# A change to a kernel

A Trainium2 kernel in raw Bass. Each change is traced through the code before it is run; then its result is given, and at the end why.

## The inputs

From the reference program:

~~~python
D_MODEL = 2048
BATCH = 1
SEQ = 512
DEPTH = 1
DEC_BATCH = 8
DEC_SEQ = 1
PAST_LEN = 2048
PAGE_SIZE = 128
D_ATT = D_MODEL // 2
D_LRU = D_MODEL - D_ATT
HEAD_DIM = 128
N_ATT_HEADS = D_ATT // HEAD_DIM
N_LRU_BLOCKS = 8
LRU_BLOCK = D_LRU // N_LRU_BLOCKS
CONV_W = 4
LRU_C = 8.0
D_FF = 4 * D_MODEL
Q_BLOCK = 128
D_IN_COLS = 3 * D_ATT + N_ATT_HEADS + 2 * D_LRU
EPS = 1e-6
NEG_INF = -1e30
kernel_name = 'hymba_rglru_fox_decode_step'
~~~

The reference program's inputs, by name, type and shape:

~~~text
x_prompt: float32 [1, 512, 2048]
x_sample: float32 [8, 1, 2048]
cache_k: float32 [1, 160, 128, 8, 128]
cache_v: float32 [1, 160, 128, 8, 128]
cache_logf: float32 [1, 160, 128, 8]
state_conv: float32 [1, 8, 3, 1024]
state_h: float32 [1, 8, 1024]
page_table: int32 [8, 16]
g_mix: float32 [1, 2048]
w_in: float32 [1, 2048, 5128]
b_f: float32 [1, 8]
w_conv: float32 [1, 4, 1024]
b_conv: float32 [1, 1024]
w_gate_a: float32 [1, 8, 128, 128]
b_gate_a: float32 [1, 1024]
w_gate_x: float32 [1, 8, 128, 128]
b_gate_x: float32 [1, 1024]
lru_lambda: float32 [1, 1024]
g_att_out: float32 [1, 1024]
g_lru_out: float32 [1, 1024]
w_out: float32 [1, 2048, 2048]
g_ffn: float32 [1, 2048]
w_up: float32 [1, 2048, 8192]
w_down: float32 [1, 8192, 2048]
g_final: float32 [2048]
~~~

## The kernel

This version passes the check below. Parts that the changes do not touch are left out, as marked.

~~~python
from contextlib import ExitStack
import concourse.bass as bass
from concourse import mybir
F32 = mybir.dt.float32
F32R = mybir.dt.float32r
I32 = mybir.dt.int32
U32 = mybir.dt.uint32
ALU = mybir.AluOpType
ACT = mybir.ActivationFunctionType
AX = mybir.AxisListType
P = 128
EPS = 1e-6
NEG = -1e30
LRU_C = 8.0
def hymba_step(nc, x_prompt, x_sample, cache_k, cache_v, cache_logf, state_conv, state_h, page_table,
# ... lines 16 to 19 left out
    SEQ, D = x_prompt.shape[1], x_prompt.shape[2]
    NB = x_sample.shape[0]
    T = SEQ + NB
    HT = T // 2
    HB = SEQ - HT
    KD = D // P
    NH, HD = cache_k.shape[3], cache_k.shape[4]
    DA = NH * HD
    NL = (D - DA) // P
# ... lines 29 to 31 left out
    TT = SEQ // P
    SCALE = float(HD) ** -0.5
    CH = 8
# ... lines 35 to 40 left out
    w_in_v = w_in[0].rearrange("(k p) c -> p k c", p=P)
# ... lines 42 to 46 left out
    COL_F, COL_X, COL_G = 3 * DA, 3 * DA + NH, 3 * DA + NH + NL * P
    U_Q, U_L = 0, NH
    U_O = U_L + 4 * NH
    U_F = U_O + KD
    U_A = U_O + CH
    T_F = U_O + 2 * KD
    KB = KD // 2
# ... lines 54 to 56 left out
    SLOT = tuple(i % 3 for i in range(UPS)) + (2, 0, 1, 2, 1, 0, 1, 2)
# ... lines 58 to 63 left out
    R_CONV, R_BCONV = 0, CW * NL
    R_BA, R_BX, R_LAM = R_BCONV + NL, R_BCONV + 2 * NL, R_BCONV + 3 * NL
    R_GATT, R_GLRU = R_LAM + NL, R_LAM + 2 * NL
    R_GMIX = R_GLRU + NL
    R_GFFN, R_GFIN = R_GMIX + KD, R_GMIX + 2 * KD
    assert R_GFIN + KD == P
    xT_spill = nc.dram_tensor("xT_spill", [P, KD, T], F32, kind="Internal").ap()
    with ExitStack() as ctx:
        def sb(name, shape, dt=F32, scope=ctx):
# ... lines 73 to 75 left out
        PS = ctx.enter_context(nc.psum_tensor("PS", [P, 8, 512], F32))
# ... lines 77 to 81 left out
        A = sb("A", [P, KD, T])
        RAW = sb("RAW", [P, 2, 2048])
# ... lines 84 to 90 left out
        WH = [sb(f"WH{s}", [P, 2048], F32R) for s in (1, 0)][::-1]
        WL = [sb(f"WL{s}", [P, 2048], F32R) for s in (1, 0)][::-1]
        ident_r = sb("ident_r", [P, P], F32R)
        ident = ident_r[:, :].bitcast(F32)
        ones = sb("ones", [P, P])
        PRM = sb("PRM", [P, P])
        first_scope, mix_scope, ffn_scope, x_scope = ExitStack(), ExitStack(), ExitStack(), ExitStack()
        XH = sb("XH", [P, KD, T], F32R, x_scope)
        XLF = sb("XLF", [P, KD, T], scope=tmp_scope)
        tmp_scope.close()
        XL = sb("XL", [P, KD, T], F32R, x_scope)
# ... lines 102 to 116 left out
        PRW = sb("PRW", [P, P], scope=first_scope)
# ... lines 118 to 120 left out
        RS0 = sb("RS0", [P, T], scope=first_scope)
# ... lines 122 to 125 left out
        FW = sb("FW", [P, KD, NH], scope=first_scope)
# ... lines 127 to 172 left out
        NMS = sb("NMS", [P, TT], scope=mix_scope)
        SUMS = sb("SUMS", [P, TT], scope=mix_scope)
# ... lines 175 to 180 left out
        SSL, SSA, RSL, RSA, NMEAN, TA, TB = (kr[:, n * T:(n + 1) * T] for n in range(7))
# ... lines 182 to 205 left out
        RING_H, RING_L = ([W[0][:, 1024:2048], W[1][:, 0:1024], W[0][:, 0:1024]] for W in (WH, WL))
        RB = [RAW[:, 1 - b // 2, 1024 * (b % 2):1024 * (b % 2 + 1)] for b in range(4)] + [t[:, :] for t in TMP]
        x_scope.close()
        YT = sb("YT", [P, TT, D])
        YS = sb("YS", [NB, D])
        raw_full = [sem(f"raw_full{s}") for s in range(2)]
        hi_done, lo_done = sem("hi_done"), sem("lo_done")
        part_hi, part_lo = sem("part_hi"), sem("part_lo")
        tile_done = sem("tile_done")
        tile_out = [sem(f"tile_out{s}") for s in range(2)]
        consts_ready, table_in, xs_in = sem("consts_ready"), sem("table_in"), sem("xs_in")
        x_in = [sem(f"x_in{j}") for j in range(TT)]
        table_t = sem("table_t")
        x_t, x_ready = sem("x_t"), [sem(f"x_ready{s}") for s in range(2)]
        xs_t, xs_ready = sem("xs_t"), sem("xs_ready")
# ... lines 221 to 224 left out
        xn_passed, nsq_ready, nsq_used, queries_saved = sem("xn_passed"), sem("nsq_ready"), sem("nsq_used"), sem("queries_saved")
        sample_hi, sample_lo, sample_ss = sem("sample_hi"), sem("sample_lo"), sem("sample_ss")
        xr_full, xr_used, x_final = [sem(f"xr_full{s}") for s in range(NXR)], sem("xr_used"), sem("x_final")
        xn_ready, xh_ready, xl_ready = sem("xn_ready"), sem("xh_ready"), sem("xl_ready")
# ... lines 229 to 234 left out
        logf_out = sem("logf_out")
# ... lines 236 to 253 left out
        tail_t, tail_ready, tail_rows, tail_out = sem("tail_t"), sem("tail_ready"), sem("tail_rows"), sem("tail_out")
# ... lines 255 to 260 left out
        f_sum, f_hi, f_lo, up_done, down_done = sem("f_sum"), sem("f_hi"), sem("f_lo"), sem("up_done"), sem("down_done")
        c_first, scaled_done, combined_done = sem("c_first"), sem("scaled_done"), sem("combined_done")
        d_out = [sem(f"d_out{g}") for g in range(2)]
        yn_ready, y_t, yt_ready, ys_ready, y_out = (
            sem("yn_ready"), sem("y_t"), [sem(f"yt_ready{s}") for s in range(2)], [sem(f"ys_ready{s}") for s in range(2)],
            sem("y_out"))
# ... lines 267 to 274 left out
        OUT_ORDER = [out_tile(u, m) for u in range(NH) for m in range(2)]
# ... lines 276 to 318 left out
            return 10 + i - UPS if i >= UPS else 5 * (i // PROD) + {0: 0, 3: 3, 6: 4}[i % PROD]
# ... lines 320 to 325 stand in the diff
        def split_tile(e):
# ... lines 327 to 331 left out
        QUARTERS = ((0, 0), (1, 1), (0, 1), (1, 0))
# ... lines 333 to 339 stand in the diff
        P_AT = [0, 128, 384, 768]
# ... lines 341 to 354 left out
        def _(sp):
# ... lines 356 to 361 left out
            def load_part(slot, src, part):
                raw = RAW[:, slot, :].rearrange("p (k c) -> p k c", c=src.shape[2])
                n = src.shape[1] // 2
                ks = slice(part * n, (part + 1) * n)
                sp.dma_start(raw[:, ks, :], src[:, ks, :]).then_inc(raw_full[slot], 16)
            def cols(view, c):
                return view[:, :, bass.ds(c, P)]
            rows = [(w_conv[0], R_CONV), (b_conv, R_BCONV), (b_gate_a, R_BA), (b_gate_x, R_BX), (lru_lambda, R_LAM),
# ... lines 370 to 395 stand in the diff
            sp.wait_ge(ss0_clear, 1)
            sp.dma_start(BF[0:NH, :], b_f.rearrange("a h -> h a")).then_inc(setup_in, 16)
            load_unit(3, 0, cols(w_in_v, 3 * P))
# ... lines 399 to 412 left out
            def out_cols(u):
                rows = slice(NH, KD) if u < CH else slice(0, NH)
                c = P * out_tile(u % CH, 0)
                return w_out_v[:, rows, c:c + 2 * P]
            def step(i, head, prev, nxt, older=True):
# ... lines 418 to 421 left out
                for q in range(4):
# ... lines 423 to 426 left out
                    if head:
                        src = [lambda: cols(w_in_v, COL_X + P * i), lambda: cols(w_in_v, COL_G + P * i),
# ... lines 429 to 490 left out
            def block(c, pos, src, after):
                b = LOADS[pos]
                sp.wait_ge(*after)
                src = src()
# ... lines 495 to 499 left out
            def up_block(c, j, r, after):
                ks, m = ((slice(0, KB), 0), (slice(0, KB), 1), (slice(KB, KD), 1), (slice(KB, KD), 0), (slice(KB, KD), 1))[r]
# ... lines 502 to 522 left out
            with sp.Fori(1, NC) as c:
# ... lines 524 to 533 stand in the diff
            sp.wait_ge(v_out, NH * 16)
        @block.gpsimd
        def _(pool):
            pool.memset(ident[:, :], 0.0).then_inc(consts_ready, 1)
# ... lines 538 to 540 left out
            pool.affine_select(out=ident_r[:, :], in_=ident_r[:, :], compare_op=ALU.not_equal, fill=1.0, base=0,
# ... lines 542 to 561 stand in the diff
            pool.affine_select(out=low[:, :], in_=ones[:, :], compare_op=ALU.is_gt, fill=0.0, base=0,
# ... lines 563 to 578 left out
            def square_sum(n):
# ... lines 580 to 582 left out
                dst, w = (SSL, T) if n < NH else (SSA, SEQ)
# ... lines 584 to 642 left out
        def _(act):
            def split_hi(n, half, tiles=None, peeled=False):
                slot, w = at(n, half)
                act.wait_ge(raw_full[slot], 32 * (w + 1))
                if not peeled:
                    act.wait_ge(tile_done, 2 * w + slot - 1 if tiles is None else tiles)
                nc.scalar.activation(WH[slot][:, :], RAW[:, slot, :], ACT.Copy).then_inc(hi_done, 1)
# ... lines 650 to 657 left out
            def head_hi(k):
                nc.scalar.activation(XH[:, k, 0:T if k >= NH else SEQ], A[:, k, 0:T if k >= NH else SEQ], ACT.Copy,
                                     scale=PRM[:, R_GATT + k:R_GATT + k + 1]).then_inc(xh_ready, 1)
            def head_square(n):
# ... lines 662 to 665 left out
                nc.scalar.activation(NSQ[n % 2][:, 0:w], A[:, k, 0:w], ACT.Square).then_inc(nsq_ready, 1)
# ... lines 667 to 673 stand in the diff
                nc.scalar.activation(A[:, k, :].rearrange("p (c t) -> p c t", c=2), pair_view(slot), ACT.Copy)\
                    .then_inc(tile_out[slot], 1)
# ... lines 676 to 679 left out
            def x_out(j, c):
                act.wait_ge(x_t, 4 * j + c + 1)
                nc.scalar.activation(x_rows(j, c), PS[:, x_bank(j, c), :].rearrange("p (k t) -> p k t", k=4), ACT.Copy)\
                    .then_inc(x_ready[0], 1)
            def square_rows(j):
                act.wait_ge(x_in[j], 16)
# ... lines 686 to 697 stand in the diff
# ... lines 698 to 702 left out
# ... lines 703 to 754 stand in the diff
            query_out(U_Q + 5, 0, 5)
# ... lines 756 to 764 left out
            nc.scalar.activation(FT[:, :, :], PS[:, 6, 0:TT * NH].rearrange("p (j h) -> p j h", j=TT), ACT.Copy,
                                 scale=-1.0 / SCALE).then_inc(cum_ready, 1)
# ... lines 767 to 820 left out
            def step(i, head, prev, older=True, final=False):
# ... lines 822 to 863 left out
                if head:
# ... lines 865 to 873 left out
                    for tr, tok, ready, stored, bank, dst in ((ktr_ps, ktok, ktok_ready, k_out, 5, new_k_p),
                                                              (vtr_ps, vtok[:, :, :], vtok_ready, v_out, 6, new_v_p)):
                        act.wait_ge(tr, i + 1)
                        if prev:
                            act.wait_ge(stored, 16 * i)
                        nc.scalar.activation(tok, PS[:, bank, :].rearrange("p (j d) -> p j d", j=TT), ACT.Copy)\
                            .then_inc(ready, 1)
                        act.wait_ge(ready, i + 1)
# ... lines 882 to 888 stand in the diff
                    slot = tile_wait(U_L + 3, 2 * i)
                    nc.scalar.activation(PT[:, T:2 * T].rearrange("p (a t) -> p a t", a=2), pair_view(slot),
                                         ACT.Gelu_apprx_tanh).then_inc(tile_out[slot], 1)
# ... lines 892 to 1040 left out
            def y_rows(k):
                act.wait_ge(y_t, k + 3)
                nc.scalar.activation(YT[:, :, k * P:(k + 1) * P], PS[:, 4 + k % 2, :].rearrange("p (j f) -> p j f", j=TT), ACT.Copy)\
                    .then_inc(yt_ready[k % 2], 1)
            def ys_rows(k):
                bank = 6 + k % 4 // 2
                act.wait_ge(y_t, k + 4)
                nc.scalar.activation(YS[:, k * P:(k + 2) * P], PS[0:NB, bank, 0:2 * P], ACT.Copy).then_inc(ys_ready[bank - 6], 1)
            def y_split(e):
                t, h = split_tile(e)
                act.wait_ge(y_t, E0 + 2 + e + 1)
# ... lines 1052 to 1057 stand in the diff
                nc.scalar.activation(YS[:, t * P:(t + 2) * P], PS[0:NB, bank, 0:2 * P], ACT.Copy).then_inc(ys_ready[bank - 6], 1)
            def square_split(e):
# ... lines 1060 to 1062 left out
                nc.scalar.activation(SQ[:, e % 2, half[h]], A[:, t, half[h]], ACT.Square).then_inc(acc_sq, 1)
                act.wait_ge(y_t, E0 + e + 1)
# ... lines 1065 to 1094 left out
            y_split(4)
            square_split(7)
            ys_split(E0)
# ... lines 1098 to 1103 stand in the diff
            act.wait_ge(inverse_done, 3)
            nc.scalar.activation(YT[:, 3, 0:D // 2], YT[:, 3, 0:D // 2], ACT.Copy, scale=RK[:, 3:4]).then_inc(y_scaled[0], 1)
            act.wait_ge(y_scaled[0], 1)
            act.dma_start(y_prompt[0, 3 * P:4 * P, 0:D // 2], YT[:, 3, 0:D // 2]).then_inc(y_out, 16)
            nc.scalar.activation(YS[:, :], YS[:, :], ACT.Copy, scale=RK[0:NB, TT:TT + 1]).then_inc(y_scaled[0], 1)
            act.wait_ge(y_scaled[0], 2)
            act.dma_start(y_sample[:, 0, :], YS[:, :]).then_inc(y_out, 16)
        @block.vector
        def _(dve):
# ... lines 1113 to 1130 left out
            def inverse_root(g, y, m, banks, tiles):
                dve.wait_ge(root_ready, g)
                V.tensor_scalar(m.rearrange("p (a t) -> p a t", a=2), PS[:, banks:banks + 2, 0:HT], 1.0 / (P * tiles), EPS,
# ... lines 1134 to 1140 stand in the diff
            V.memset(BF[:, :], 0.0)
            V.memset(MS0[:, :], 1.0).then_inc(ss0_clear, 1)
            V.memset(PS[:, 4:6, :], 0.0)
# ... lines 1144 to 1161 stand in the diff
                                           ALU.mult, ALU.mult).then_inc(xn_ready, 1)
# ... lines 1163 to 1185 stand in the diff
            inverse(RK0[:, :], MS0[:, :]).then_inc(inverse_done, 1)
            dve.wait_ge(inverse_done, 1)
# ... lines 1188 to 1199 stand in the diff
            V.tensor_tensor(YH[:, :].rearrange("p (a t) -> p a t", a=2), PS[:, 4:6, 0:HT],
                            RS0[:, :].rearrange("p (a t) -> p a t", a=2), ALU.mult)
            for n in range(2):
                V.tensor_tensor(SEL[:, n, :], ident[:, 2 * VQ * n:2 * VQ * n + NH], ident[:, 2 * VQ * n + VQ:2 * VQ * n + VQ + NH], ALU.add)
# ... lines 1204 to 1241 left out
                .then_inc(state_ready, 1)
# ... lines 1243 to 1249 stand in the diff
            dve.wait_ge(gather_in, 32)
# ... lines 1251 to 1503 left out
            def add_heads(u):
                for m, tmp_t in enumerate((TA, TB)):
                    slot = tile_wait(U_O + KD + 2 * u + m, 0)
                    V.tensor_tensor(tmp_t.rearrange("p (c t) -> p c t", c=2), pair_view(slot), RSA.rearrange("p (c t) -> p c t", c=2),
                                    ALU.mult).then_inc(tile_out[slot], 1)
                    dve.drain()
                    k = out_tile(u, m)
# ... lines 1511 to 1517 stand in the diff
            split_lo(U_A, 0)
# ... lines 1519 to 1712 left out
            def y_rows(k):
                dve.wait_ge(y_t, k + 3)
                V.tensor_copy(YT[:, :, k * P:(k + 1) * P], PS[:, 5, :].rearrange("p (j f) -> p j f", j=TT)).then_inc(yt_ready[1], 1)
            def y_split(e):
                t, h = split_tile(e)
                dve.wait_ge(y_t, E0 + 2 + e + 1)
                V.tensor_copy(YT[:, 2 * h:2 * h + 2, t * P:(t + 1) * P],
                              PS[:, 5, 2 * P * h:2 * P * (h + 1)].rearrange("p (j f) -> p j f", j=2)).then_inc(yt_ready[1], 1)
# ... lines 1721 to 1724 left out
            def scaled_rows(j, cols):
                V.tensor_scalar(YT[:, j, cols], YT[:, j, cols], RK[:, j:j + 1], None, ALU.mult).then_inc(y_scaled[1], 1)
# ... lines 1727 to 1757 left out
            y_split(5)
            add_split(7)
            scaled_rows(1, left)
            scaled_rows(1, right)
# ... lines 1762 to 1774 stand in the diff
        def _(pe):
            mm = nc.tensor.matmul
            def products(xh, xl, wh, wl, dsts, kts, insert={}, first=True, last=True, ready=None, used=None):
                for n, k in enumerate(kts):
                    if ready and n in ready:
                        pe.wait_ge(*ready[n])
                    for x in (xh, xl):
                        for c in range(2):
                            mm(dsts[c], wh(k), x[:, k, c * HT:(c + 1) * HT], start=first and n == 0 and x is xh, stop=False)
                    for f in insert.get(2 * n, ()):
                        f()
                    for c in range(2):
                        ins = mm(dsts[c], wl(k), xh[:, k, c * HT:(c + 1) * HT], start=False, stop=last and n == len(kts) - 1)
                    if used and n < KD - 1:
                        ins.then_inc(used, 1)
                    if n < len(kts) - 1:
                        for f in insert.get(2 * n + 1, ()):
                            f()
                return ins
            def unit(n, half, tile, tile_half, insert={}, kts=range(KD), first=True, last=True, ready=None, halves=False, used=None):
# ... lines 1795 to 1801 stand in the diff
                        pe.wait_ge(lo_done, 2 * w + slot + 1)
                    if not (isinstance(tw, int) and tw == 0):
                        pe.wait_ge(tile_out[pair], tw)
                ins = products(XH, XL, lambda k: WH[slot][:, k * P:(k + 1) * P], lambda k: WL[slot][:, k * P:(k + 1) * P],
                               [PS[:, 2 * pair + c, 0:HT] for c in range(2)], kts, insert, first, last, ready, used)
                if last:
                    ins.then_inc(tile_done, 1)
                for f in insert.get(2 * KD - 1, ()):
                    f()
                return ins
            def out_products(u, m, kts, insert={}, ready=None):
                slot, _ = at(U_O + u, 0)
                pair, tw = at(U_O + 2 * u + m, 0)
                k0 = NH if u < CH else 0
                if kts[0] == k0:
                    pe.wait_ge(tile_out[pair], tw)
                last = kts[-1] == k0 + NH - 1
                ins = products(XH, XL, lambda k: WH[slot][:, (2 * (k - k0) + m) * P:(2 * (k - k0) + m + 1) * P],
                               lambda k: WL[slot][:, (2 * (k - k0) + m) * P:(2 * (k - k0) + m + 1) * P],
                               [PS[:, 2 * pair + c, 0:HT] for c in range(2)], kts, insert, kts[0] == k0, last, ready)
                if last:
                    ins.then_inc(tile_done, 1)
            def out_unit(u, insert={}):
                slot, w = at(U_O + u, 0)
                k0 = NH if u < CH else 0
# ... lines 1827 to 1847 stand in the diff
                    ins = mm(PS[:, banks + c, 0:HT], ones[:, :], total[:, c * HT:(c + 1) * HT], start=True, stop=True)
                ins.then_inc(ss_done, 1)
            tr = nc.tensor.transpose
            pe.wait_ge(consts_ready, 5)
            for n in range(20):
                tr(PS[:, 7, 0:P], ident[:, :], ident[:, :])
            pe.wait_ge(xs_in, 16)
# ... lines 1855 to 1879 stand in the diff
                           start=k < 4, stop=k >= KD - 4, skip_group_check=True)
            def norm_rows():
                pe.wait_ge(dg_ready, 1)
                mm(PS[:, 7, :], ones[:, :], DG[:, :, :].rearrange("p j k -> p (j k)"), start=True, stop=True)
                mm(PS[:, 6, KD * NB:(KD + 1) * NB], ones[0:NB, :], DGS[:, :], start=True, stop=True).then_inc(rs0_ps, 1)
# ... lines 1885 to 1893 left out
            def forget_rows():
                pe.wait_ge(yh_ready, 1)
                for j in range(TT):
# ... lines 1897 to 1907 stand in the diff
                ins = tr(PS[:, 4 + h // 4, (h % 4) * P:(h % 4 + 1) * P], LG[:, :, h], ident[:, :])
# ... lines 1909 to 2031 left out
            def step(i, head, prev, older=True, final=False):
# ... lines 2033 to 2088 left out
                for q in range(4):
                    insert = {n: places(q, n) for n in range(2 * KD)}
                    if final and q == 3:
# ... lines 2092 to 2094 left out
                        unit(U_L + q, 2 * i, U_L + q, 2 * i, {n - KD: f for n, f in insert.items() if n >= KD},
                             kts=range(0, NH), first=False)
# ... lines 2097 to 2116 left out
            slot, w = at(U_O, 0)
# ... lines 2118 to 2124 stand in the diff
                    values(last_b - 1, 14, 2)
# ... lines 2126 to 2132 left out
            out_unit(4, {3: [lambda: values(last_b, 8, NVS)], 13: [last_states], 25: [merge_sums], 29: [lambda: values(last_b, 12, NVS)]})
# ... lines 2134 to 2140 stand in the diff
            def residual_sums():
                pe.wait_ge(acc_used, KD + 2)
                pe.wait_ge(ms_read, 2)
                for c in range(2):
                    ins = mm(PS[:, 4 + c, 0:HT], ones[:, :], ACC[:, c * HT:(c + 1) * HT], start=True, stop=True)
# ... lines 2146 to 2152 stand in the diff
            OPERAND = ((XH[:, 0:KB, FIRST], XL[:, 0:KB, FIRST]), (TH[0], TL[0]), (TH[1], TL[1]),
                       (XH[:, KB:KD, FIRST], XL[:, KB:KD, FIRST]), (XH[:, 0:KB, SECOND], XL[:, 0:KB, SECOND]),
                       (XH[:, KB:KD, SECOND], XL[:, KB:KD, SECOND]), (TH[2], TL[2]))
            BANK = (0, 1, 2, 0, 2, 1, 2)
            def up_pair(c, j):
                n = pair_count(c, j)
                for q in range(PROD):
                    i = PROD * j + q
                    xh, xl = OPERAND[q]
                    wh, wl = RING_H[SLOT[i]], RING_L[SLOT[i]]
# ... lines 2163 to 2228 left out
            def y_rows(j, n):
                bank = 6 + n // 2
                if j == 0 and n == 0:
                    pe.wait_ge(d_out[1], KD // 2 * (NC - 1) + 2)
                pe.wait_ge(yn_ready, 4 * j + n + 1)
                if not (isinstance(j, int) and 4 * j + n < 2):
                    pe.wait_ge(yt_ready[n % 2], 2 * j + n // 2)
                if n % 2 == 0 and not (isinstance(j, int) and j == 0):
                    pe.wait_ge(ys_ready[bank - 6], j)
                tr(PS[0:NB, bank, (n % 2) * P:(n % 2 + 1) * P], GA[:, n % 2, SEQ:T], ident[:, :])
                for t in range(TT):
                    ins = tr(PS[:, 4 + n % 2, t * P:(t + 1) * P], GA[:, n % 2, t * P:(t + 1) * P], ident[:, :])
                ins.then_inc(y_t, 1)
# ... lines 2242 to 2256 left out
            for kts in ([0, 1], [2], [3]):
                for k in kts:
                    hidden_wait(c, k)
                for m in range(2):
                    ins = down_tile(c, 0, m, 2 + m, kts)
                    if kts == [3]:
                        ins.then_inc(down_done, 1)
# ... lines 2264 to 2266 left out
            for t in range(2, E0):
                if t % 2 == 0:
                    pe.wait_ge(f_lo, op_count(c, UPS + t // 2) + 1)
# ... lines 2270 to 2276 stand in the diff
                             skip_group_check=True)
                if TT - 1 in tiles:
                    ins = mm(dst[0:NB, TT:TT + 1], src[:, SEQ:T], ones[:, 0:1], start=False, stop=not first, skip_group_check=True)
                return ins
            def y_split(e):
                t, h = split_tile(e)
                bank = 6 + t % 4 // 2
                pe.wait_ge(yn_ready, E0 + e + 1)
                pe.wait_ge(yt_ready[e % 2], E0 // 2 + e // 2)
                if h:
                    if t % 2 == 0:
                        pe.wait_ge(ys_ready[bank - 6], E0 // 4)
                    tr(PS[0:NB, bank, (t % 2) * P:(t % 2 + 1) * P], GA[:, e % 2, SEQ:T], ident[:, :])
                for j in (2 * h, 2 * h + 1):
                    ins = tr(PS[:, 4 + e % 2, j * P:(j + 1) * P], GA[:, e % 2, j * P:(j + 1) * P], ident[:, :])
                ins.then_inc(y_t, 1)
# ... lines 2293 to 2298 left out
            def split_products(e, insert):
# ... lines 2300 to 2303 left out
                dst = PS[:, split_bank(e), 0:HT]
# ... lines 2305 to 2327 left out
def kernel(**inputs):
# ... lines 2329 to 2332 left out
    B, S, D = a['x_prompt'].shape
# ... lines 2334 to 2345 left out
~~~

## The check

Each version is built for the chip and then run in the instruction-level simulator with its race detector on. The run must end, and the outputs must be finite and agree with the reference within bounds. A version can fail by a data race, a semaphore race, a deadlock, NaN or inf, wrong values, a read of memory that it has not written, or a refusal by the build. The simulator fills memory that was never written with NaN and refuses most reads of bytes that still belong to an earlier tile. The race detector takes semaphore waits and drains, with what follows from them, as order. Queue order serves between TensorE's matmuls and transposes, except in the row-tile case below; on another engine it does not order a compute instruction's write after an earlier compute instruction's read, whatever the distance. It also counts as data races, when nothing orders them, two engines on one PSUM bank and 32-partition quadrant, reads included; two matmuls from different row tiles of one tiling mode into one bank and quadrant; and two Pool instructions in which different Q7 cores both read or both write the same 16 partitions, the cores being counted from each operand's start partition. A wait on an engine's compute instruction covers its earlier compute instructions. Most reads of SBUF or PSUM bytes last written under another tensor's name are refused, padding included.

## Change 1, to the kernel above

~~~diff
--- before.py
+++ after.py
@@ -320,6 +320,7 @@
         U_SCALED = U_Q + 4
         QUARTER_0, QUARTER_1 = slice(0, 512), slice(512, 1024)
         FIRST_HALF, SECOND_HALF = slice(0, 1024), slice(1024, 2048)
+        SET = [slice(0, 2 * P), slice(2 * P, T)]
         half = [slice(0, HT), slice(HT, T)]
         E0 = KD - 4
         TOKENS = [slice(0, 2 * P), slice(2 * P, T)]
@@ -333,7 +334,10 @@
         def x_rows(j, c):
             return A[:, 4 * c:4 * c + 4, j * P:(j + 1) * P]
         def x_bank(j, c):
-            return c + 4 if j == TT - 1 and c > 1 else c
+            return (1, 3, 7, 6)[c] if j > 1 else c
+        def set_run(m):
+            a = 2 * m * 512 + 2 * P
+            return PS[:, :, :].rearrange("p b n -> p (b n)")[:, a:a + T]
         def pair_view(pair):
             return PS[:, 2 * pair:2 * pair + 2, 0:HT]
         S_AT = [(4, 0), (4, 128), (5, 0), (6, 0)]
@@ -370,26 +374,28 @@
                     (g_att_out, R_GATT), (g_lru_out, R_GLRU), (g_mix, R_GMIX), (g_ffn, R_GFFN),
                     (g_final.rearrange("(a n) -> a n", a=1), R_GFIN)]
             sp.dma_start(XS[:, :], x_sample[:, 0, :]).then_inc(xs_in, 16)
-            for j in range(TT):
+            def load_x(j):
                 sp.dma_start(XT[:, j, :], x_prompt[0, j * P:(j + 1) * P, :]).then_inc(x_in[j], 16)
-                for src, r in rows[4 * j:4 * j + 4]:
-                    n = src.shape[0] * src.shape[1] // P
-                    sp.dma_start(PRW[r:r + n, :], src.rearrange("a (n q) -> (a n) q", q=P)).then_inc(table_in, 16)
             def load_first(slot, k0, k1, done):
-                raw = RAW[:, slot, :].rearrange("p (k c) -> p k c", c=P)
-                sp.dma_start(raw[:, k0:k1, :], cols(w_in_v, P * slot)[:, k0:k1, :]).then_inc(done, 16)
-            load_first(0, 0, 4, y_out)
-            load_first(0, 4, 8, logf_out)
-            load_first(1, 0, 8, tail_out)
-            load_first(0, 8, 12, raw_full[0])
-            load_first(0, 12, 16, raw_full[0])
-            sp.wait_ge(x_in[0], 16)
-            sp.dma_start(FW[:, :, :], w_in_v[:, :, COL_F:COL_F + NH]).then_inc(x_in[0], 16)
-            load_first(1, 8, 12, raw_full[1])
-            load_first(1, 12, 16, raw_full[1])
+                raw = RAW[:, slot, :].rearrange("p (k c) -> p k c", c=2 * P)
+                sp.dma_start(raw[:, k0:k1, :], w_in_v[:, 8 * slot + k0:8 * slot + k1, 0:2 * P]).then_inc(done, 16)
+            load_x(0)
+            for src, r in rows:
+                n = src.shape[0] * src.shape[1] // P
+                sp.dma_start(PRW[r:r + n, :], src.rearrange("a (n q) -> (a n) q", q=P)).then_inc(table_in, 16)
+            load_x(1)
+            load_first(0, 0, 2, y_out)
+            load_first(0, 2, 4, logf_out)
+            load_first(0, 4, 6, raw_full[0])
+            load_first(0, 6, 8, raw_full[0])
+            load_first(1, 0, 4, tail_out)
+            load_first(1, 4, 6, raw_full[1])
+            load_first(1, 6, 8, raw_full[1])
+            load_x(2)
+            load_x(3)
             load_unit(2, 0, cols(w_in_v, 2 * P))
-            sp.wait_ge(x_ready[0], 5)
-            sp.wait_ge(x_ready[1], 11)
+            sp.wait_ge(x_ready[0], 7)
+            sp.wait_ge(x_ready[1], 9)
             sp.wait_ge(xs_ready, 2)
             sp.dma_start(xT_spill, A[:, :, :]).then_inc(spilled, 16)
             sp.dma_start(PGT[:, :], page_table.rearrange("(a b) n -> a (b n)", a=1)).then_inc(setup_in, 16)
@@ -524,10 +530,11 @@
                 up_blocks(c)
                 down_blocks(c)
             left, right = slice(0, D // 2), slice(D // 2, D)
-            for j, cols, done in ((0, left, 1), (0, right, 2), (1, left, 3), (1, right, 4), (2, left, 5), (3, right, 6), (2, right, 7)):
+            for j, cols, done in ((0, left, 1), (0, right, 2), (1, left, 3), (1, right, 4), (2, slice(0, D // 4), 5),
+                                   (2, slice(D // 4, D // 2), 6), (3, right, 7), (2, right, 8)):
                 sp.wait_ge(y_scaled[1], done)
                 sp.dma_start(y_prompt[0, j * P:(j + 1) * P, cols], YT[:, j, cols]).then_inc(y_out, 16)
-            sp.wait_ge(y_out, (2 * TT + 2) * 16)
+            sp.wait_ge(y_out, (2 * TT + 3) * 16)
             sp.wait_ge(logf_out, 3 * 16)
             sp.wait_ge(tail_out, 8 * 16)
             sp.wait_ge(k_out, NH * 16)
@@ -542,20 +549,6 @@
                                pattern=[[-1, P]], channel_multiplier=1).then_inc(consts_ready, 1)
             pool.affine_select(out=maskneg[:, :], in_=maskneg[:, :], compare_op=ALU.is_ge, fill=NEG, base=0,
                                pattern=[[-1, P]], channel_multiplier=1).then_inc(consts_ready, 1)
-            pool.wait_ge(part_hi, 2)
-            pool.wait_ge(part_lo, 2)
-            pool.wait_ge(tail_out, 16)
-            for n, cols in enumerate((slice(0, 512), slice(512, 1024))):
-                pool.tensor_copy(WH[1][:, cols], RAW[:, 1, cols]).then_inc(part_hi, 1)
-                pool.wait_ge(part_hi, n + 3)
-                pool.tensor_tensor(WL[1][:, cols], RAW[:, 1, cols], WH[1][:, cols].bitcast(F32), ALU.subtract).then_inc(part_lo, 1)
-            pool.wait_ge(raw_full[1], 32)
-            pool.wait_ge(hi_done, 1)
-            pool.tensor_copy(WH[1][:, SECOND_HALF], RAW[:, 1, SECOND_HALF]).then_inc(hi_done, 1)
-            pool.wait_ge(hi_done, 2)
-            pool.wait_ge(lo_done, 1)
-            pool.tensor_tensor(WL[1][:, SECOND_HALF], RAW[:, 1, SECOND_HALF], WH[1][:, SECOND_HALF].bitcast(F32), ALU.subtract)\
-                .then_inc(lo_done, 1)
             pool.wait_ge(x_t, KD)
             pool.wait_ge(xs_t, 1)
             pool.wait_ge(ss0_ready, 1)
@@ -667,7 +660,7 @@
             def lru_tile(u, m):
                 k = out_tile(u, m)
                 slot = tile_wait(U_O + 2 * u + m, 0)
-                act.wait_ge(xl_ready, 2 * KD + (k + NH) % KD + 1)
+                act.wait_ge(xl_ready, 3 * KD + (k + NH) % KD + 1)
                 act.wait_ge(nsq_ready, (k + NH) % KD + 1)
                 if k < NH:
                     act.wait_ge(queries_saved, 1)
@@ -686,12 +679,13 @@
                 act.drain()
                 return nc.scalar.activation(scratch, XT[:, j, :].rearrange("p (a n) -> p a n", a=4), ACT.Square,
                                             accum_out=MS0[:, j:j + 1])
-            def raw_hi(*ks):
+            def raw_hi(c, *ks):
                 for k in ks:
-                    nc.scalar.activation(XH[:, k, :], A[:, k, :], ACT.Copy, scale=PRM[:, R_GMIX + k:R_GMIX + k + 1]).then_inc(xh_ready, 1)
-            def first_part(cols, full):
-                act.wait_ge(full, 16)
-                nc.scalar.activation(WH[0][:, cols], RAW[:, 0, cols], ACT.Copy).then_inc(part_hi, 1)
+                    nc.scalar.activation(XH[:, k, SET[c]], A[:, k, SET[c]], ACT.Copy, scale=PRM[:, R_GMIX + k:R_GMIX + k + 1])\
+                        .then_inc(xh_ready, 1)
+            def part(slot, cols, done):
+                nc.scalar.activation(WH[slot][:, cols], RAW[:, slot, cols], ACT.Copy).then_inc(done, 1)
+            act.dma_start(FW[:, :, :], w_in_v[:, :, COL_F:COL_F + NH]).then_inc(table_in, 16)
             act.wait_ge(ss0_clear, 1)
             nc.scalar.activation(RK0[:, :], MS0[:, :], ACT.Sqrt)
             act.drain()
@@ -703,52 +697,69 @@
             nc.scalar.activation(A[:, :, SEQ:T], PS[:, 6, 0:KD * NB].rearrange("p (k b) -> p k b", k=KD), ACT.Copy)\
                 .then_inc(xs_ready, 1)
             x_out(0, 3)
-            x_out(1, 3)
             act.wait_ge(table_t, 1)
             nc.scalar.activation(PRM[:, :], PS[:, 7, 0:P], ACT.Copy).then_inc(xs_ready, 1)
+            x_out(1, 1)
+            act.wait_ge(y_out, 16)
+            part(0, QUARTER_0, part_hi)
+            act.wait_ge(xs_ready, 2)
+            act.wait_ge(x_ready[1], 4)
+            raw_hi(0, 0, 1)
+            act.wait_ge(logf_out, 16)
+            part(0, QUARTER_1, part_hi)
+            raw_hi(0, 2, 3)
+            x_out(1, 3)
+            act.wait_ge(raw_full[0], 32)
+            part(0, SECOND_HALF, hi_done)
+            act.wait_ge(x_ready[0], 2)
+            raw_hi(0, 4, 5, 6, 7)
+            act.wait_ge(tail_out, 16)
+            part(1, FIRST_HALF, part_hi)
+            act.wait_ge(x_ready[1], 5)
+            raw_hi(0, 8, 9, 10, 11)
+            act.wait_ge(raw_full[1], 32)
+            part(1, SECOND_HALF, hi_done)
+            act.wait_ge(x_ready[0], 3)
+            raw_hi(0, 12, 13, 14, 15)
+            x_out(2, 1)
             x_out(2, 3)
             x_out(3, 1)
-            first_part(QUARTER_0, y_out)
-            act.wait_ge(x_ready[1], 10)
-            act.wait_ge(xs_ready, 2)
-            raw_hi(0, 1)
-            first_part(QUARTER_1, logf_out)
-            raw_hi(2, 3)
-            act.wait_ge(x_ready[0], 4)
-            raw_hi(4, 5)
-            act.wait_ge(raw_full[0], 32)
-            nc.scalar.activation(WH[0][:, SECOND_HALF], RAW[:, 0, SECOND_HALF], ACT.Copy).then_inc(hi_done, 1)
-            raw_hi(6, 7)
+            act.wait_ge(x_ready[1], 8)
+            raw_hi(1, 0, 1, 2)
             x_out(3, 3)
-            act.wait_ge(x_ready[1], 11)
-            raw_hi(8, 9, 10, 11)
+            raw_hi(1, 3)
+            act.wait_ge(x_ready[0], 6)
+            raw_hi(1, 4, 5, 6, 7)
+            act.wait_ge(x_ready[1], 9)
+            raw_hi(1, 8, 9)
             square_rows(1)
-            act.wait_ge(x_ready[0], 5)
-            raw_hi(12, 13)
+            raw_hi(1, 10, 11)
+            act.wait_ge(x_ready[0], 7)
+            raw_hi(1, 12)
             square_rows(2)
-            raw_hi(14, 15)
+            raw_hi(1, 13, 14, 15)
             square_rows(3).then_inc(ss0_ready, 1)
             act.wait_ge(ms0_ready, 1)
             nc.scalar.activation(RK0[:, :], MS0[:, :], ACT.Sqrt).then_inc(root0_ready, 1)
             act.wait_ge(raw_full[0], 64)
-            act.wait_ge(tile_done, 1)
-            nc.scalar.activation(WH[0][:, FIRST_HALF], RAW[:, 0, FIRST_HALF], ACT.Copy).then_inc(part_hi, 1)
+            act.wait_ge(xn_passed, 1)
+            part(0, FIRST_HALF, part_hi)
             act.wait_ge(rs0_ps, 1)
             nc.scalar.activation(RS0[:, 0:SEQ], PS[:, 7, :], ACT.Copy)
             nc.scalar.activation(RS0[:, SEQ:T], PS[:, 6, KD * NB:(KD + 1) * NB], ACT.Copy).then_inc(rs0_ready, 1)
-            nc.scalar.activation(WH[0][:, SECOND_HALF], RAW[:, 0, SECOND_HALF], ACT.Copy).then_inc(hi_done, 1)
+            part(0, SECOND_HALF, hi_done)
             def query_out(n, half, k):
                 slot = tile_wait(n, half)
                 nc.scalar.activation(A[:, one(k), :].rearrange("p a (c t) -> p (a c) t", c=2),
                                      pair_view(slot), ACT.Copy).then_inc(tile_out[slot], 1)
-            split_hi(U_Q + 3, 0)
+            split_hi(U_Q + 3, 0, 2)
             split_hi(U_Q + 4, 0)
             act.wait_ge(absneg_ready, 1)
             nc.scalar.activation(Z1[:, :, :], Z0[:, :, :], ACT.Exp).then_inc(expneg_ready, 1)
             split_hi(U_Q + 5, 0)
             act.wait_ge(xn_ready, KD)
             for k in range(KD):
-                act.wait_ge(*((xn_passed, k + 1) if k < KD - 1 else (tile_done, U_SCALED + 1)))
+                act.wait_ge(*((xn_passed, k + 2) if k < KD - 1 else (tile_done, U_SCALED + 1)))
                 nc.scalar.activation(XH[:, k, :], XN[:, k, :], ACT.Copy).then_inc(xh_ready, 1)
             split_hi(U_Q + 6, 0)
             split_hi(U_Q + 7, 0)
@@ -882,7 +893,7 @@
                         act.dma_start(dst[0, 0, :, one(i), :].rearrange("(j p) a d -> p j (a d)", p=P), tok)\
                             .then_inc(stored, 16)
                     if final:
-                        act.wait_ge(xn_passed, KD)
+                        act.wait_ge(xn_passed, KD + 1)
                         act.wait_ge(lru_done, i)
                         for h in range(NL - 1):
                             head_hi(NH + h)
@@ -1052,6 +1063,10 @@
                 nc.scalar.activation(YT[:, 2 * h:2 * h + 2, t * P:(t + 1) * P],
                                      PS[:, 4, 2 * P * h:2 * P * (h + 1)].rearrange("p (j f) -> p j f", j=2), ACT.Copy)\
                     .then_inc(yt_ready[0], 1)
+            def last_rows():
+                act.wait_ge(y_t, E0 + 2 + 8)
+                nc.scalar.activation(YT[:, 2:4, (KD - 1) * P:KD * P], PS[:, 5, 2 * P:4 * P].rearrange("p (j f) -> p j f", j=2), ACT.Copy)\
+                    .then_inc(yt_ready[1], 1)
             def ys_split(t):
                 bank = 6 + t % 4 // 2
                 act.wait_ge(y_t, E0 + 2 + 4 + t - E0 + 2)
@@ -1098,6 +1113,7 @@
             y_split(6)
             act.wait_ge(ms_read, 5)
             nc.scalar.activation(RK[:, 2:], MS[:, 2:], ACT.Sqrt).then_inc(root_ready, 1)
+            last_rows()
             ys_split(E0 + 2)
             act.wait_ge(yt_ready[0], E0 // 2 + 4)
             act.wait_ge(yt_ready[1], E0 // 2 + 4)
@@ -1134,7 +1150,7 @@
                                 ALU.mult, ALU.add).then_inc(ms_read, 1)
                 return inverse(y, m)
             def head_lo(k):
-                dve.wait_ge(xh_ready, 2 * KD + (k + NH) % KD + 1)
+                dve.wait_ge(xh_ready, 3 * KD + (k + NH) % KD + 1)
                 w = T if k >= NH else SEQ
                 V.scalar_tensor_tensor(XL[:, k, 0:w], A[:, k, 0:w], PRM[:, R_GATT + k:R_GATT + k + 1],
                                        XH[:, k, 0:w].bitcast(F32), ALU.mult, ALU.subtract).then_inc(xl_ready, 1)
@@ -1144,18 +1160,13 @@
             def x_out(j, c):
                 dve.wait_ge(x_t, 4 * j + c + 1)
                 V.tensor_copy(x_rows(j, c), PS[:, x_bank(j, c), :].rearrange("p (k t) -> p k t", k=4)).then_inc(x_ready[1], 1)
-            def raw_lo(*ks):
+            def raw_lo(c, *ks):
                 for k in ks:
-                    dve.wait_ge(xh_ready, k + 1)
-                    V.scalar_tensor_tensor(XL[:, k, :], A[:, k, :], PRM[:, R_GMIX + k:R_GMIX + k + 1], XH[:, k, :].bitcast(F32),
-                                           ALU.mult, ALU.subtract).then_inc(xl_ready, 1)
-            def first_part(n, cols):
-                dve.wait_ge(part_hi, n + 1)
-                V.tensor_tensor(WL[0][:, cols], RAW[:, 0, cols], WH[0][:, cols].bitcast(F32), ALU.subtract).then_inc(part_lo, 1)
-            def second_part(count):
-                dve.wait_ge(hi_done, count)
-                V.tensor_tensor(WL[0][:, SECOND_HALF], RAW[:, 0, SECOND_HALF], WH[0][:, SECOND_HALF].bitcast(F32), ALU.subtract)\
-                    .then_inc(lo_done, 1)
+                    dve.wait_ge(xh_ready, KD * c + k + 1)
+                    V.scalar_tensor_tensor(XL[:, k, SET[c]], A[:, k, SET[c]], PRM[:, R_GMIX + k:R_GMIX + k + 1],
+                                           XH[:, k, SET[c]].bitcast(F32), ALU.mult, ALU.subtract).then_inc(xl_ready, 1)
+            def part(slot, cols, done):
+                V.tensor_tensor(WL[slot][:, cols], RAW[:, slot, cols], WH[slot][:, cols].bitcast(F32), ALU.subtract).then_inc(done, 1)
             def normalized_x(*ks):
                 for k in ks:
                     V.scalar_tensor_tensor(XN[:, k, :], A[:, k, :], PRM[:, R_GMIX + k:R_GMIX + k + 1], RS0[:, :],
@@ -1163,23 +1174,40 @@
             def scaled_query(n):
                 slot = tile_wait(n, 0)
                 dve.wait_ge(xn_ready, n + 1)
-                V.tensor_tensor(A[:, n, :].rearrange("p (a t) -> p a t", a=2), pair_view(slot),
-                                RS0[:, :].rearrange("p (a t) -> p a t", a=2), ALU.mult).then_inc(tile_out[slot], 1)
-            for j in range(TT - 1):
-                for c in range(3):
-                    x_out(j, c)
-            x_out(TT - 1, 0)
-            first_part(0, QUARTER_0)
-            raw_lo(0, 1, 2, 3)
-            first_part(1, QUARTER_1)
-            raw_lo(4, 5, 6, 7)
-            x_out(TT - 1, 2)
-            second_part(1)
-            raw_lo(8, 9)
-            dve.wait_ge(x_in[0], 32)
+                if n < 2:
+                    V.tensor_tensor(A[:, n, :], set_run(n), RS0[:, :], ALU.mult).then_inc(tile_out[slot], 1)
+                else:
+                    V.tensor_tensor(A[:, n, :].rearrange("p (a t) -> p a t", a=2), pair_view(slot),
+                                    RS0[:, :].rearrange("p (a t) -> p a t", a=2), ALU.mult).then_inc(tile_out[slot], 1)
+            for c in range(3):
+                x_out(0, c)
+            x_out(1, 0)
+            dve.wait_ge(part_hi, 1)
+            part(0, QUARTER_0, part_lo)
+            raw_lo(0, 0, 1)
+            dve.wait_ge(part_hi, 2)
+            part(0, QUARTER_1, part_lo)
+            raw_lo(0, 2, 3)
+            dve.wait_ge(hi_done, 1)
+            part(0, SECOND_HALF, lo_done)
+            raw_lo(0, 4, 5)
+            x_out(1, 2)
+            raw_lo(0, 6, 7)
+            dve.wait_ge(part_hi, 3)
+            part(1, FIRST_HALF, part_lo)
+            raw_lo(0, 8, 9, 10, 11)
+            dve.wait_ge(hi_done, 2)
+            part(1, SECOND_HALF, lo_done)
+            raw_lo(0, 12, 13, 14, 15)
+            x_out(2, 0)
+            x_out(2, 2)
+            x_out(3, 0)
+            raw_lo(1, 0, 1)
+            x_out(3, 2)
+            raw_lo(1, 2, 3, 4, 5, 6, 7)
             V.tensor_tensor(FG[:, :, :], FW[:, :, :], PRM[:, R_GMIX:R_GMIX + KD].unsqueeze(2).to_broadcast([P, KD, NH]), ALU.mult)\
                 .then_inc(fg_ready, 1)
-            raw_lo(*range(10, KD))
+            raw_lo(1, *range(8, KD))
             dve.wait_ge(ss0_ready, 1)
             V.tensor_scalar(MS0[:, :], MS0[:, :], 1.0 / D, EPS, ALU.mult, ALU.add).then_inc(ms0_ready, 1)
             dve.wait_ge(root0_ready, 1)
@@ -1188,12 +1216,14 @@
             V.tensor_tensor(DG[:, :, :], ident[:, :].unsqueeze(1).to_broadcast([P, TT, P]),
                             RK0[:, 0:TT].unsqueeze(2).to_broadcast([P, TT, P]), ALU.mult)
             V.tensor_scalar(DGS[:, :], ident[0:NB, 0:NB], RK0[0:NB, TT:TT + 1], None, ALU.mult).then_inc(dg_ready, 1)
-            first_part(4, FIRST_HALF)
+            dve.wait_ge(part_hi, 4)
+            part(0, FIRST_HALF, part_lo)
             dve.wait_ge(rs0_ready, 1)
             normalized_x(0)
             dve.wait_ge(spilled, 16)
             scaled_query(0)
-            second_part(3)
+            dve.wait_ge(hi_done, 3)
+            part(0, SECOND_HALF, lo_done)
             normalized_x(1, 2)
             scaled_query(1)
             V.memset(YF[:, :, :], 0.0)
@@ -1243,7 +1273,7 @@
             scaled_query(3)
             split_lo(U_Q + 5, 0)
             for k in range(KD):
-                dve.wait_ge(xh_ready, KD + k + 1)
+                dve.wait_ge(xh_ready, 2 * KD + k + 1)
                 V.tensor_tensor(XL[:, k, :], XN[:, k, :], XH[:, k, :].bitcast(F32), ALU.subtract).then_inc(xl_ready, 1)
             scaled_query(4)
             split_lo(U_Q + 6, 0)
@@ -1511,7 +1541,7 @@
                     V.tensor_tensor(A[:, k, :], A[:, k, :], tmp_t, ALU.add).then_inc(x_final, 1)
             def ffn_lo(a):
                 k = OUT_ORDER[a]
-                dve.wait_ge(xh_ready, 3 * KD + a + 1)
+                dve.wait_ge(xh_ready, 4 * KD + a + 1)
                 V.scalar_tensor_tensor(XL[:, k, :], A[:, k, :], PRM[:, R_GFFN + k:R_GFFN + k + 1], XH[:, k, :].bitcast(F32),
                                        ALU.mult, ALU.subtract).then_inc(xl_ready, 1)
             inverse_root(2, RSA, TA, 6, NH)
@@ -1762,13 +1792,13 @@
             dve.wait_ge(ss_done, 5)
             V.tensor_scalar(MS[:, 2:TT], PS[:, 0, 2:TT], 1.0 / D, EPS, ALU.mult, ALU.add)
             V.tensor_scalar(MS[0:NB, TT:TT + 1], PS[0:NB, 0, TT:TT + 1], 1.0 / D, EPS, ALU.mult, ALU.add).then_inc(ms_read, 1)
-            y_split(7)
             dve.wait_ge(root_ready, 5)
             inverse(RK[:, 2:], MS[:, 2:]).then_inc(inverse_done, 1)
             dve.wait_ge(inverse_done, 3)
             dve.wait_ge(yt_ready[0], E0 // 2 + 4)
             dve.wait_ge(yt_ready[1], E0 // 2 + 4)
-            scaled_rows(2, left)
+            scaled_rows(2, slice(0, D // 4))
+            scaled_rows(2, slice(D // 4, D // 2))
             scaled_rows(3, right)
             scaled_rows(2, right)
         @block.tensor
@@ -1795,7 +1825,7 @@
                 slot, w = at(n, half)
                 pair, tw = at(tile, tile_half)
                 if halves:
-                    pe.wait_ge(part_lo, 5)
+                    pe.wait_ge(part_lo, 4)
                     ready = {KD // 2: (lo_done, 2 * w + slot + 1)}
                 if first:
                     if not halves:
@@ -1827,21 +1857,25 @@
                 pe.wait_ge(lo_done, 2 * w + slot + 1)
                 for m in range(2):
                     out_products(u, m, range(k0, k0 + NH), {n - 2 * NH * m: f for n, f in insert.items()})
-            def first_pair(lag, insert):
-                for t in range(KD + lag):
-                    for slot, k in ((0, t), (1, t - lag)):
-                        if not 0 <= k < KD:
-                            continue
-                        pe.wait_ge(xl_ready, k + 1)
-                        if k in (0, KD // 4):
-                            pe.wait_ge(part_lo, 2 * slot + k // 4 + 1)
-                        if k == KD // 2:
-                            pe.wait_ge(lo_done, slot + 1)
-                        ins = products(XH, XL, lambda k: WH[slot][:, k * P:(k + 1) * P], lambda k: WL[slot][:, k * P:(k + 1) * P],
-                                       [PS[:, 2 * slot + c, 0:HT] for c in range(2)], [k], first=k == 0, last=k == KD - 1)
-                        if k == KD - 1:
+            def first_pair(c, insert):
+                for k in range(KD):
+                    pe.wait_ge(xl_ready, KD * c + k + 1)
+                    if c == 0 and k in (0, 2, 8):
+                        pe.wait_ge(part_lo, {0: 1, 2: 2, 8: 3}[k])
+                    if c == 0 and k in (4, 12):
+                        pe.wait_ge(lo_done, {4: 1, 12: 2}[k])
+                    for m in range(2):
+                        dst = PS[:, 2 * m, 2 * P:4 * P] if c == 0 else PS[:, 2 * m + 1, 0:T - 2 * P]
+                        n = 2 * (k % 8) + m
+                        wh, wl = (W[k // 8][:, n * P:(n + 1) * P] for W in (WH, WL))
+                        mm(dst, wh, XH[:, k, SET[c]], start=k == 0, stop=False)
+                        mm(dst, wh, XL[:, k, SET[c]], start=False, stop=False)
+                        ins = mm(dst, wl, XH[:, k, SET[c]], start=False, stop=k == KD - 1)
+                        if c == 1 and k == KD - 1:
                             ins.then_inc(tile_done, 1)
-                    for f in insert.get(t, ()):
+                    if c == 1 and k == 7:
+                        ins.then_inc(xn_passed, 1)
+                    for f in insert.get(k, ()):
                         f()
             def norm_sums(total, banks):
                 for c in range(2):
@@ -1855,25 +1889,25 @@
             for k in range(KD):
                 ins = tr(PS[:, 6, k * NB:(k + 1) * NB], XS[:, k * P:(k + 1) * P], ident[0:NB, 0:NB])
             ins.then_inc(xs_t, 1)
-            for j in range(TT):
+            def x_tile(j):
                 pe.wait_ge(x_in[j], 16)
                 for c in range(4):
-                    if j and c < 3:
-                        pe.wait_ge(x_ready[1], 3 * (j - 1) + c + 1)
-                    elif j:
-                        pe.wait_ge(x_ready[0], j)
-                    if x_bank(j, c) > 3:
-                        pe.wait_ge(xs_ready, 2)
+                    if j == 1:
+                        pe.wait_ge(*((x_ready[1], c + 1) if c < 3 else (x_ready[0], 1)))
+                    if j == 2:
+                        pe.wait_ge(*((x_ready[0], c + 2) if c < 2 else (xs_ready, 2)))
+                    if j == 3:
+                        pe.wait_ge(*((x_ready[1], 6 + c // 2) if c % 2 == 0 else (x_ready[0], 4 + c // 2)))
                     for n in range(4):
                         k = 4 * c + n
                         ins = tr(PS[:, x_bank(j, c), n * P:(n + 1) * P], XT[:, j, k * P:(k + 1) * P], ident[:, :])
                     ins.then_inc(x_t, 1)
-                if j == 2:
-                    pe.wait_ge(table_in, 16 * 10)
-                    tr(PS[:, 7, 0:P], PRW[:, :], ident[:, :]).then_inc(table_t, 1)
+            x_tile(0)
+            pe.wait_ge(table_in, 16 * 11)
+            tr(PS[:, 7, 0:P], PRW[:, :], ident[:, :]).then_inc(table_t, 1)
+            x_tile(1)
             def forget_sums():
                 pe.wait_ge(fg_ready, 1)
-                pe.wait_ge(x_ready[0], 5)
                 for k in range(KD):
                     for c in range(2):
                         mm(PS[VQ * (k % 4):VQ * (k % 4) + NH, 4 + c, 0:HT], FG[:, k, :], A[:, k, c * HT:(c + 1) * HT],
@@ -1897,11 +1931,12 @@
                     mm(PS[:, 4, j * NH:(j + 1) * NH], YH[:, j * P:(j + 1) * P], FOLD[:, :], start=j == 0, stop=True, skip_group_check=True)
                 mm(PS[0:NB, 4, TT * NH:(TT + 1) * NH], YH[:, SEQ:T], FOLD[:, :], start=False, stop=True, skip_group_check=True)\
                     .then_inc(logit_t, 1)
-            first_pair(5, {12: [forget_sums], 16: [norm_rows]})
+            first_pair(0, {11: [lambda: x_tile(2)], 13: [lambda: x_tile(3)]})
+            first_pair(1, {KD - 1: [forget_sums, norm_rows]})
             unit(U_Q + 2, 0, U_Q + 2, 0, {17: [state_rows], 21: [forget_rows]}, halves=True)
             unit(U_Q + 3, 0, U_Q + 3, 0)
             unit(U_SCALED, 0, U_SCALED, 0, used=xn_passed)
-            unit(U_SCALED + 1, 0, U_SCALED + 1, 0, ready={k: (xl_ready, KD + k + 1) for k in range(KD)})
+            unit(U_SCALED + 1, 0, U_SCALED + 1, 0, ready={k: (xl_ready, 2 * KD + k + 1) for k in range(KD)})
             pe.wait_ge(gather_in, 32)
             pe.wait_ge(absneg_ready, 1)
             for h in range(NH):
@@ -2118,7 +2153,7 @@
             pe.wait_ge(lo_done, 2 * w + slot + 1)
             for k in range(NH, KD):
                 for m in range(2):
-                    out_products(0, m, [k], ready={0: (xl_ready, 2 * KD + k - NH + 1)})
+                    out_products(0, m, [k], ready={0: (xl_ready, 3 * KD + k - NH + 1)})
                 if k == NH + 4:
                     values(last_b - 1, 12, 2)
                 if k == KD - 2:
@@ -2134,7 +2169,7 @@
             out_unit(5, {9: [lambda: value_cols(last_b)], 17: [lru_sums]})
             out_unit(6, {7: [att_sums]})
             out_unit(7, {13: [sample_rows]})
-            pe.wait_ge(xl_ready, 3 * KD)
+            pe.wait_ge(xl_ready, 4 * KD)
             pe.wait_ge(sample_lo, 1)
             for u in range(CH, 2 * CH):
                 out_unit(u)
@@ -2146,7 +2181,7 @@
                 ins.then_inc(ss_done, 1)
             for n in range(CF):
                 if n == 0:
-                    unit(U_F, 0, T_F, 0, {21: [residual_sums]}, kts=OUT_ORDER, ready={a: (xl_ready, 3 * KD + a + 1) for a in range(KD)})
+                    unit(U_F, 0, T_F, 0, {21: [residual_sums]}, kts=OUT_ORDER, ready={a: (xl_ready, 4 * KD + a + 1) for a in range(KD)})
                 else:
                     unit(U_F + n, 0, T_F + n, 0)
             FIRST, SECOND = slice(0, HT), slice(HT, T)
@@ -2270,7 +2305,7 @@
                 if t >= 4:
                     pe.wait_ge(d_out[0], added(t - 2 - E0))
                 down_tile(c, t // 2, t % 2, t % 2, range(CF),
-                          {2: [lambda: y_rows((t - 2) // 4, (t - 2) % 4)]}).then_inc(down_done, 1)
+                          {3 if t == 2 else 2: [lambda: y_rows((t - 2) // 4, (t - 2) % 4)]}).then_inc(down_done, 1)
             def token_sums(src, tiles, dst, first):
                 for t in tiles:
                     ins = mm(dst[:, t:t + 1], src[:, t * P:(t + 1) * P], ones[:, 0:1], start=first and t == tiles[0], stop=not first,
~~~

### Trace

1. Hunks in order.
- Constants: `SET` gives tokens 0..255 and 256..519 (T = 520, HT = 260). `x_bank` is c for j = 0, 1 and (1,3,7,6)[c] for j = 2, 3. `set_run` is a flat PSUM run of 520 from column 1024m+256.
- SP loads: x tiles, `PRW` rows and first weights reordered, with RAW now [8 k, 256 cols] per slot; `FW` moves to ACT on `table_in`.
- SP end: eight output stores, `y_out` total changed.
- Pool: the slot 1 split and its waits are removed.
- ACT: new order of `x_out`, `part`, `raw_hi(c, ...)`; `xh_ready` constants shifted by KD; `last_rows` added.
- DVE: new order of `x_out`, `part`, `raw_lo(c, ...)`; `scaled_query` reads `set_run` for n < 2; `xl_ready` constants shifted; `y_split(7)` removed; row 2 left scaled in two pieces.
- PE: `first_pair(c, insert)` works per token set, `x_tile(j)` is a function, `part_lo` waits go 5 to 4, and one down-tile insert is moved.

2. Weight layout. `load_first(slot, k0, k1)` takes k = 8*slot+k0 and columns 0..255. In `first_pair`, k = 0 uses W[0] chunks n = 0, 1, which are bytes of QUARTER_0. k = 2 uses n = 4, 5, the start of QUARTER_1. k = 4 uses n = 8, SECOND_HALF. k = 8 uses W[1] n = 0, and k = 12 its second half. The waits `{0: 1, 2: 2, 8: 3}` on `part_lo` and `{4: 1, 12: 2}` on `lo_done` match the DVE order Q0, Q1, slot 0 second, slot 1 first, slot 1 second. The fourth `part_lo` comes from unit 2, which agrees with `pe.wait_ge(part_lo, 4)`.

3. Does the reload of WH[0] catch unread weights? ACT waits `xn_passed` ≥ 1, which PE increments at c == 1, k == 7 after the m = 1 product, the last use of W[0]. WL[0] follows through `part_hi` 4. The later `used` counts are shifted by one: `k + 2` and `KD + 1`. Consistent.

4. Counts of x copies. DVE's `x_ready[1]` order: (0,0)1, (0,1)2, (0,2)3, (1,0)4, (1,2)5, (2,0)6, (2,2)7, (3,0)8, (3,2)9. ACT's `x_ready[0]` order: (0,3)1, (1,1)2, (1,3)3, (2,1)4, (2,3)5, (3,1)6, (3,3)7.
`x_tile(1)`: bank c waits for x_ready[1] ≥ c+1, or x_ready[0] ≥ 1 for bank 3. Good.
`x_tile(2)`: bank 1 waits x_ready[0] ≥ 2, the (1,1) copy; bank 3 waits ≥ 3, the (1,3) copy; banks 7 and 6 wait `xs_ready` ≥ 2.
`x_tile(3)`: banks 1 and 7 wait x_ready[1] ≥ 6 and 7; banks 3 and 6 wait x_ready[0] ≥ 4 and 5. All of these name the right earlier reader.

5. Who last read banks 0 and 2 before the products enter them? With c == 0, `dst = PS[:, 2 * m, 2 * P:4 * P]`: m = 0 is bank 0, columns 256..511, and m = 1 is bank 2, columns 256..511. Tile 1 was transposed into banks 0..3 by `x_tile(1)`. Bank 0 is copied out by DVE `x_out(1, 0)` and bank 2 by DVE `x_out(1, 2)`.
At k = 0 PE waits `xl_ready` ≥ 1 and `part_lo` ≥ 1 and no more. DVE runs:
`x_out(1, 0)`, `part(0, QUARTER_0, part_lo)`, `raw_lo(0, 0, 1)`, `part(0, QUARTER_1, ...)`, `raw_lo(0, 2, 3)`, `part(0, SECOND_HALF, lo_done)`, `raw_lo(0, 4, 5)`, then `x_out(1, 2)`.
For bank 0 the copy is `x_ready[1]` 4, and ACT waits 4 before `raw_hi(0, 0, 1)`. DVE waits `xh_ready` 1 before the first `xl_ready`. The chain closes bank 0.

6. Is bank 2 closed by another wait? The k = 0, m = 1 product starts after `xl_ready` = 1, which comes from `raw_lo` of k = 0. That precedes `x_out(1, 2)` by eight DVE instructions. `part_lo` = 1 precedes it too. ACT's wait `x_ready[1], 5` stands before `raw_hi(0, 8, ...)`, so it reaches PE only at k = 8. PE's own earlier waits in `x_tile(1)`, x_ready[1] ≥ 1..3 and x_ready[0] ≥ 1, cover tile 0 only. After `x_tile(1)` the printed PE stream goes through function definitions to `first_pair(0, ...)`; the left-out lines 1885 to 1893 lie between two such definitions.
Nothing orders the DVE read of `PS[:, 2, :]` (all 512 columns) before the PE write of bank 2 columns 256..511 with `start=k == 0`.

7. What follows? The read waits only `x_t` ≥ 7, and PE passed that long before. The two engines touch one bank on all four quadrants, and even the same bytes. The Trainium skill's PSUM page says a TensorE write and a VectorE read of one bank and quadrant at the same time are a collision. Where the products come first, the k = 10 and k = 11 chunks of tokens 128..255 are overwritten before being copied to A. In either arrangement the accesses are unordered.

8. Banks 1 and 3 in pass 1. `first_pair(1)` at k = 0 waits `xl_ready` ≥ 17. Its `raw_hi(1, 0, 1, 2)` follows ACT `x_out(3, 1)` (bank 3) and x_ready[1] ≥ 8, the `x_out(3, 0)` copy of bank 1. Closed.

9. `set_run(m)`: columns 256..511 of bank 2m, then 0..263 of bank 2m+1, 520 in all, equal to `A[:, n, :]`. The order matches tokens. `tile_done` is incremented for m = 0 and m = 1 at c = 1, k = 15, so it still totals 2.

10. `FW`: ACT's DMA adds to `table_in`; ten rows plus one is 11, and PE waits 16*11 before `table_t`. ACT waits `table_t` before its `raw_hi`, and DVE waits that, before reading FW. Closed.

11. Tail: `y_out` gets 8 from SP, 2 from ACT and 1 from `load_first`: 11 = 2*TT+3. `last_rows` waits the same `y_t` as `y_split(7)` did (E0+2+8) and keeps the `yt_ready[1]` increment, so DVE's wait for it can still be met. No cycle appears there: ACT's `root_ready` precedes it and needs only `ms_read`.

12. Weighing. Step 6 is a missing order on every schedule, early in the program. Wrong values in A may accompany it, but the race detector should meet the bank 2 conflict first. Forecast: a data race between PE's first bank 2 product and DVE's `x_out(1, 2)`.

Verdict before the run: it fails with a data race (chance of passing: 4 in 100).

### Result

The version failed with a data race.

~~~text
PsumBankConflict: PSUM bank conflict (core 0): DVE READ(PS) and the earlier PE WRITE(PS) both use PSUM bank 2, partitions 0-31, and nothing orders them: the earlier instruction is PE instruction #93 and engine DVE is only synchronized with PE instructions through #69.
Prior Instruction I-6019 :  PE Matmult out=[dt.float32@PS_set+1280:[[4096, 128], [1, 256]]] in=[dt.float32r@XH_set+1560:[[8320, 128], [1, 256]], dt.float32r@WL0_set+896:[[2048, 128], [1, 128]]] start_tensor_calc=False stop_tensor_calc=False tile_size=(128, 128) tile_position=(0, 0) 
Current Instruction I-3982 : DVE TensorCopy wait:S[x_t]>=7 out=[dt.float32@A_set+4288:[[8320, 128], [520, 4], [1, 128]]] in=[dt.float32@PS_set+1024:[[4096, 128], [1, 512]]]  update:S[x_ready1]++1
~~~

## Trying a fix

Step 6 found this. PE instruction #93 writes `PS_set+1280`, bank 2, while DVE's `x_out(1, 2)`, waiting `x_t` >= 7, reads from +1024. PE needs `x_ready[1]` >= 5 before bank 2; a PE wait supplies it and keeps the new DVE order.

~~~diff
--- before.py
+++ after.py
@@ -1932,4 +1932,5 @@
                 mm(PS[0:NB, 4, TT * NH:(TT + 1) * NH], YH[:, SEQ:T], FOLD[:, :], start=False, stop=True, skip_group_check=True)\
                     .then_inc(logit_t, 1)
+            pe.wait_ge(x_ready[1], 5)
             first_pair(0, {11: [lambda: x_tile(2)], 13: [lambda: x_tile(3)]})
             first_pair(1, {KD - 1: [forget_sums, norm_rows]})
~~~

The fifth `x_ready[1]` increment comes from `x_out(1, 2)`, so both bank 0 and bank 2 are read before any product. No cycle: DVE needs only `x_t` >= 7, already given, and ACT copies that need no product. The sixth increment needs `x_t` >= 9, which PE gives after this wait, so the count is safe. The remaining risk is a second fault in the large reordering, perhaps through left-out lines. Chance of passing: 82 in 100.

The patched version passed the check.

The passing run bears out that PE's wait for `x_ready[1]` ≥ 5 orders bank 2, and the check met no further fault; the patched version was not run on a chip. The patch cures the fault. It gives up starting PE's products beside DVE's splits up to k = 5, and holds the k = 0 bank 0 products longer than that bank needs. Moving `x_out(1, 2)` up to follow `x_out(1, 0)` is another place to mend; no run tested it.

## Why change 1 failed

A product, with `start` or without, that is to follow another engine's copy out of the same bank and quadrant must be ordered after that copy. The rule comes from the message ("nothing orders them") and the check's terms. Before the change, DVE ran `x_out(2, 2)`, bank 2's last copy, ahead of its first `raw_lo`, so `xl_ready` ≥ 1 covered it. On a chip such overlap can give wrong reads, as the Trainium skill's PSUM page has it.

The trace in hindsight. The forecast was right. Step 6 decided it, with bank 2 still awaiting `x_out(1, 2)` when products may start; step 7's k = 10 and 11 recount correctly.

Step 12 names PE's first bank 2 product, which is unordered as it says. The message names a later one of the same run of products, the last with k = 3, m = 1.

Step 1 swaps two names. The shifted constant in the ACT hunks is an `xl_ready` wait (in `lru_tile`), and the DVE hunks shift `xh_ready` waits. The forecast does not rest on this.

Step 6's k = 8 holds for the ACT wait it names, but `xl_ready` 7 at k = 6 already covers the copy, because `raw_lo(0, 6, 7)` follows it.

That `last_rows` copies the rows of `y_split(7)` rests on the left-out `split_tile`. The patched version keeps the tail unchanged and passes, which bears it out in the simulator only.

To carry over. When matmuls are moved ahead of the copies that empty PSUM, list for each bank its last reader. Then check, bank by bank, that some wait before the first product orders it after that reader.
